# Four-branch attention and recurrence layer with mixture-of-experts feed-forward

A Trainium2 kernel in raw Bass, and a series of changes to it. Each change is traced through the code, then its result is given.

The kernel normalises the input, projects it, and computes four branches that gates merge before an output projection, a second normalisation and a feed-forward of 16 experts taken as 8 pairs. Weights arrive on the sync queue through a ring of 6 SBUF slots, each with its own semaphore in `w_ld`; the tensor engine writes products to `ps`, and the scalar and vector engines take them from there. In the expert stage `silus` applies `Silu` to PSUM tiles, the vector engine multiplies `hh` by the gate rows in `gbc`, and the output tiles are added into `hres`. All order between engines comes from explicit semaphore counts. Each pair uses twelve weight chunks: the slot guards release chunks 0 to 7 on `e_h1` and `e_h3`, and chunks 8 to 11 on `e_y`.

## The inputs

The reference program's inputs, by name, type and shape:

~~~text
x_prompt: float32 [1, 512, 1024]
x_sample: float32 [8, 1, 1024]
cache_k_a: float32 [1, 160, 128, 4, 64]
cache_v_a: float32 [1, 160, 128, 4, 64]
state_ret: float32 [1, 8, 4, 64, 64]
state_lru_h: float32 [1, 8, 256]
state_lru_conv: float32 [1, 8, 3, 256]
state_gla: float32 [1, 8, 4, 32, 64]
page_table: int32 [8, 16]
meta: float32 [16, 1024]
norm1: float32 [1, 1024]
w_in: float32 [1, 1024, 3088]
qn: float32 [1, 32]
kn: float32 [1, 32]
lam: float32 [1, 4, 32]
an: float32 [1, 64]
rn: float32 [1, 64]
conv_w: float32 [1, 4, 256]
conv_b: float32 [1, 256]
lru_wa: float32 [1, 4, 64, 64]
lru_ba: float32 [1, 256]
lru_wx: float32 [1, 4, 64, 64]
lru_bx: float32 [1, 256]
lru_lam: float32 [1, 256]
gla_w2: float32 [1, 16, 128]
gla_b: float32 [1, 128]
gn: float32 [1, 64]
w_branch: float32 [1, 4, 256, 1024]
w_merge: float32 [1, 1024, 4096]
b_merge: float32 [1, 4096]
w_out: float32 [1, 1024, 1024]
norm2: float32 [1, 1024]
rg_w: float32 [1, 1024, 4]
rg_b: float32 [1, 4]
re_w: float32 [1, 1024, 16]
re_b: float32 [1, 16]
ex_w1: float32 [1, 16, 1024, 256]
ex_w3: float32 [1, 16, 1024, 256]
ex_w2: float32 [1, 16, 256, 1024]
~~~

## The kernel

This version passes the check below. Parts that the changes do not touch are left out, as marked.

~~~python
from contextlib import ExitStack
import concourse.bass as bass
from concourse import mybir
F32 = mybir.dt.float32
I32 = mybir.dt.int32
ALU = mybir.AluOpType
ACT = mybir.ActivationFunctionType
X = mybir.AxisListType.X
P = 128
DM = 1024
KT = DM // P
META, SEQ, DEC = 16, 512, 8
L = META + SEQ
T = L + DEC
HT = T // 2
N = SEQ + DEC
HN = N // 2
NB = 5
TAIL = L - 4 * P
H = 4
PAST, PAGE = 2048, 128
PAGES = PAST // PAGE
HALF = PAGES // 2
SLOTS = PAGES + 1
XT = L + 2 * DEC
NV = 2
GROUPS = 64 // NV
NE = 16
PAIRS = NE // 2
RB = N // NB
WCH = 1280
RING = 6
EPS = 1e-6
LAM0 = 0.8 - 0.6
NEG = -1.0e30
C_ID, C_PERM, C_B32, C_B64, C_ONE = 0, 128, 256, 384, 512
C_SEL = 640
C_COS = C_SEL + 159
C_SIN = C_COS + T
C_DT = C_SIN + T
C_MASK = C_DT + H * L
C_DEC = C_MASK + 144
C_GAM = C_DEC + NB * H
C_NEW = C_GAM + 2
C_EPS = C_NEW + 1
C_W = C_EPS + 1
V_N1, V_N2, V_QN, V_KN, V_AN, V_RN, V_GN = 0, 8, 16, 17, 18, 19, 20
V_CW, V_CB, V_BA, V_BX, V_LL, V_GB, V_BM, V_RB = 22, 30, 32, 34, 36, 38, 39, 71
V_LAM, V_ST = 91, 219
V_WA = V_ST + 64
V_WX = V_WA + 256
V_RW = V_WX + 256
V_DA = V_RW + 160
V_G2 = V_DA + 128
V_W = V_G2 + 128
PROJ = (["AQ0", "AQ1", "AK0", "AK1", "V0", "V1", "V2", "V3", "AMS0", "AMS1", "AMS2", "AMS3",
# ... lines 57 to 63 left out
AT = {name: i for i, name in enumerate(PROJ)}
UNIT0 = AT["BK0"]
CHUNKS = ["AQ0", "AQ1", "AK0", "AK1", "V0", "V1", "V2", "V3", "BQ0", "BQ1", "BK0", "BK1",
          "BG0", "BG1", "CX0", "CX1", "CG0", "CG1", "DQ", "DK", "DV0", "DV1", "DR0", "DR1"]
N_IN = len(CHUNKS)
MERGES = [f"G{n}{m}" for n in "BC" for m in range(KT)] + [f"GD{m}" for m in range(KT)] + [f"GA{m}" for m in range(KT)]
BR = {"A": 0, "B": 2, "C": 4, "D": 6}
CH = CHUNKS + MERGES + ["DP0", "DP1"] + [f"WO{m}" for m in range(KT)]
CAT = {name: i for i, name in enumerate(CH)}
def program(nc, w_in, w_mg, w_dp, w_out, w_ex, xT_d, const_d, vec_d, ret0_d, gla0_d, kc, vc, pt, o):
    with ExitStack() as ctx:
        def sb(name, cols, dt=F32):
            return ctx.enter_context(nc.sbuf_tensor(name, [P, cols], dt))
        def sem(name):
            return ctx.enter_context(nc.semaphore(name))
        def scratch(name, shape):
            return nc.dram_tensor(name, shape, F32, kind="Internal").ap()
# ... lines 81 to 103 left out
        pts = ctx.enter_context(nc.sbuf_tensor("pts", [1, DEC * PAGES], I32))
        ps = ctx.enter_context(nc.psum_tensor("ps", [P, 8, 512], F32))
        def cc(at, n=1, rows=slice(0, P)):
            return cst[rows, at:at + n]
        def vv(at, n=1, rows=slice(0, P)):
            return vec[rows, at:at + n]
        def view(t, off, *dims):
            n = 1
            for d in dims:
                n *= d
            a = t[:, off:off + n]
            if len(dims) == 1:
                return a
            names = "abcd"[:len(dims)]
            return a.rearrange(f"p ({' '.join(names)}) -> p {' '.join(names)}", **dict(zip(names[1:], dims[1:])))
# ... lines 119 to 131 left out
        ptv = view(cst, C_COS, 2, N)
        kvv = view(kv, 0, SLOTS, 256)
        kvb = [kvv[:, 0:HALF, :], kvv[:, HALF:SLOTS, :]]
        asq, arr = view(tmp, 0, 4, T), view(tmp, 4 * T, 4, T)
        prb = view(tmp, 0, 2, 2, L)
        wtb = view(tmp, 4 * L, 2, NB, P)
        rot = view(qb, 0, 2, T)
        xc = view(qb, 2 * T, 2, T)
        atb = view(tmp, 0, 2, 512)
        kdv = view(tmp, 1024, NB, 256)
        rv = view(tmp, 2304, 2, DEC, 64)
        rs0 = view(qb, 0, 2, DEC, 64)
        rst = sgd[0:64, 2000:2256].rearrange("p (h v) -> p h v", h=H)
        bn, bsd = view(tmp, 0, 2, N), view(sgt, 0, 2, N)
        osq, osd = view(kv, 0, 2, N), view(kv, 2 * N, 2, N)
        rr, ri = view(tmp, 0, 2, T), view(tmp, 2 * T, 2, T)
        aa, th = view(tmp, 4 * T, 2, T), view(tmp, 6 * T, 2, T)
        xxs = view(small, 0, 2, DEC, 4)
        cst_out = view(small, 64, 2, 36)
        sc = small[:, 136:200]
        S = view(cst, C_DT, DEC, SLOTS, 8)
        W = view(cst, C_DT + 1088, DEC, SLOTS, 4)
        mx, sm = view(cst, C_DT + 1632, 64), view(cst, C_DT + 1696, 64)
        mxb, mx1 = cst[0:64, C_DT + 1760:C_DT + 1888], cst[0:64, C_DT + 1888:C_DT + 1889]
        Mb = view(cst, C_DT + 1900, DEC, 8)
        qbc = view(qb, 0, DEC, 256)
        qk8 = sgt[0:DEC, 0:512]
        vb = view(tmp, 0, 2, NV, XT)
        pbv = view(tmp, 2 * NV * XT, 2, NV, L)
        dg = view(sgd, 0, 2, T)
        das = sgt[0:16, 0:T]
        hres = view(tmp, 0, KT, N)
        sq = view(br, 0, KT, N)
        hh = view(br, 0, 4, N)
        gbc = view(br, 4 * N, 2, N)
        si, rstd = view(sgd, 0, 2, N), view(sgd, 2 * N, N)
        lg = view(sgd, 3 * N, NB, 20)
        gate = view(sgd, 3 * N + 100, NB, NE)
        rt = view(sgd, 3 * N + 180, 20, NB, 4)
        gT = sgt[0:NE, 0:N]
        w_ld = [sem(f"w_ld{i}") for i in range(RING)]
        ld_x, ld_c, ld_v, ld_pt, ld_g0 = sem("ld_x"), sem("ld_c"), sem("ld_v"), sem("ld_pt"), sem("ld_g0")
        ld_rs, ld_q = sem("ld_rs"), sem("ld_q")
        x_sq, x_used = sem("x_sq"), sem("x_used")
        xms, xsd, xn_ok = sem("xms"), sem("xsd"), sem("xn_ok")
        pj, pj_free = sem("pj"), sem("pj_free")
        a_sq, a_ok = sem("a_sq"), sem("a_ok")
        t8, t8_ev, s_qk, s_v = sem("t8"), sem("t8_ev"), sem("s_qk"), sem("s_v")
        sco, smx, sexp, scomb = sem("sco"), sem("smx"), sem("sexp"), sem("scomb")
        swt, swt_ev, sav, sav_ev = sem("swt"), sem("swt_ev"), sem("sav"), sem("sav_ev")
        rot_ok, conv_ok = sem("rot_ok"), sem("conv_ok")
        at_s, at_w, at_o, ob_ev = sem("at_s"), sem("at_w"), sem("at_o"), sem("ob_ev")
        kt_t, kd_ok, st_mm, st_ev = sem("kt_t"), sem("kd_ok"), sem("st_mm"), sem("st_ev")
        rs_ok, ro_mm, b_raw = sem("rs_ok"), sem("ro_mm"), sem("b_raw")
        b_cen, b_sq, br_ok = sem("b_cen"), sem("b_sq"), sem("br_ok")
        c_par, c_act, c_q, c_ok, c_out = sem("c_par"), sem("c_act"), sem("c_q"), sem("c_ok"), sem("c_out")
        mg, mg_used = sem("mg"), sem("mg_used")
        kv_ld = [sem("kv_ld0"), sem("kv_ld1")]
        k_used, v_used = sem("k_used"), sem("v_used")
        s_mx, s_mxt, s_mx1, s_mxm, s_sub, s_exp, s_sum, s_tot, s_w = [sem(f"smp{i}") for i in range(9)]
        s_av, a_raw, a_osq = sem("s_av"), sem("a_raw"), sem("a_osq")
        la_z, la_e, la_m, dg_in, s_dv = sem("la_z"), sem("la_e"), sem("la_m"), sem("dg_in"), sem("s_dv")
        vb_ld = [sem("vb_ld0"), sem("vb_ld1")]
        vb_s0, g_scan, g_st, g_p, g_mm = sem("vb_s0"), sem("g_scan"), sem("g_st"), sem("g_p"), sem("g_mm")
        d_raw, d_sq = sem("d_raw"), sem("d_sq")
        wo, wo_free, ld_x2 = sem("wo"), sem("wo_free"), sem("ld_x2")
        h_sq, n2, n2_sd, t_ok = sem("h_sq"), sem("n2"), sem("n2_sd"), sem("t_ok")
        lgm, r1, r2, g_ok, g_t, g_ev = sem("lgm"), sem("r1"), sem("r2"), sem("g_ok"), sem("g_t"), sem("g_ev")
        s_gate, gb_ld = sem("s_gate"), sem("gb_ld")
        e_h1, e_s, e_h3, e_t, e_h, e_y, e_acc = [sem(f"e_{k}") for k in ("h1", "s", "h3", "t", "h", "y", "acc")]
        dch, ach, pch, outs = sem("dch"), sem("ach"), sem("pch"), sem("outs")
        y_out = sem("y_out")
        kv0, ea_ok, rst_out, rs_out = sem("kv0"), sem("ea_ok"), sem("rst_out"), sem("rs_out")
        k_out, par, lam_e, c_st, d_sd = sem("k_out"), sem("par"), sem("lam_e"), sem("c_st"), sem("d_sd")
        block = ctx.enter_context(nc.Block())
        class Chain:
            def __init__(self, eng, s):
                self.eng, self.s, self.n = eng, s, 0
            def __call__(self, ins):
                self.n += 1
                ins.then_inc(self.s, 1)
                self.eng.wait_ge(self.s, self.n)
        def bank2(pair, w, base=0):
            return ps[:, 2 * pair + base:2 * pair + base + 2, 0:w]
        def fold(a, w):
            return a.rearrange("p (a b) -> p a b", a=2)
        POOL_OUTS = 4
        @block.sync
        def _(sp):
            def reader_done(c):
                name = CH[c]
                if name in MERGES and name[1] != "D":
                    sp.wait_ge(pj, AT["P" + name[1:]] + 1)
                elif name.startswith("DP"):
                    sp.wait_ge(pj, AT[f"PD{4 * int(name[2]) + 3}"] + 1)
                elif name.startswith("WO"):
                    sp.wait_ge(wo, int(name[2]) + 1)
                else:
                    sp.wait_ge(pj, AT[name] + 1)
            def chunk(c):
                name = CH[c]
                if c >= RING:
                    reader_done(c - RING)
                if name in CHUNKS:
                    src, n = w_in[c], 1024
                elif name in MERGES:
                    src, n = w_mg[c - N_IN], 1280
                elif name.startswith("DP"):
                    src, n = w_dp[int(name[2])], 1024
                else:
                    src, n = w_out[int(name[2])], 1024
                s = c % RING
                sp.dma_start(ring[:, s * WCH:s * WCH + n], src).then_inc(w_ld[s], 16)
            def cache(j):
                b, half, is_v = j % 16 // 2, j % 2, j // 16
                if j >= 2:
                    i = j - 2
                    sp.wait_ge(*((k_used, i + 1) if i < 16 else (v_used, i - 15)))
                if j == 0:
                    sp.wait_ge(ld_pt, 16)
                    sp.wait_ge(kv0, 1)
                src = vc if is_v else kc
                for g in range(HALF):
                    at = b * PAGES + half * HALF + g
                    page = sp.value_load(pts[0:1, at:at + 1], min_val=0, max_val=kc.shape[0] - 1)
                    sp.dma_start(kvb[half][:, g, :], src[bass.ds(page, 1), :, :].rearrange("a p c -> (a p) c"))\
                      .then_inc(kv_ld[half], 16)
                if half:
                    if j == 1:
                        sp.wait_ge(s_qk, 16)
                        sp.wait_ge(s_v, 16)
                    row = scr_v[b:b + 1, 0:256] if is_v else scr_qk[b:b + 1, 256:512]
                    sp.dma_start(kvb[1][0:1, HALF, :], row).then_inc(kv_ld[1], 16)
            def values(j):
                if j >= 2:
                    sp.wait_ge(g_p, j - 1)
                    sp.wait_ge(g_st, j - 1)
                else:
                    sp.wait_ge(s_dv, 16)
                    sp.wait_ge(br_ok, 2)
                for h in range(H):
                    src = scr_dv[h * 64 + j * NV:h * 64 + (j + 1) * NV, :]
                    sp.dma_start(vb[32 * h:32 * h + 32, j % 2, :, :], src.partition_broadcast(32))\
                      .then_inc(vb_ld[j % 2], 16)
            sp.dma_start(xraw, xT_d).then_inc(ld_x, 16)
            for c in range(RING):
                chunk(c)
            sp.dma_start(pts[0:1, :], pt).then_inc(ld_pt, 16)
            sp.dma_start(g0[:, :], gla0_d).then_inc(ld_g0, 16)
            c = RING
            while c < CAT["BG0"]:
                chunk(c)
                c += 1
            sp.wait_ge(xn_ok, 1)
            cache(0)
            cache(1)
            while c < CAT["GB0"]:
                chunk(c)
                c += 1
            sp.wait_ge(rot_ok, 4)
            sp.dma_start(rs0, ret0_d).then_inc(ld_rs, 16)
            sp.wait_ge(sav, 16)
            for h in range(H):
                sp.dma_start(rv[64 * (h % 2):64 * (h % 2) + 64, h // 2, :, :],
                             scr_v[:, 256 + h * 64:256 + h * 64 + 64].partition_broadcast(64)).then_inc(ld_rs, 16)
            while c < CAT["GC0"]:
                chunk(c)
                c += 1
            sp.wait_ge(br_ok, 2)
            sp.wait_ge(rs_out, 16)
            sp.dma_start(qbc, scr_qk[:, 0:256].partition_broadcast(P)).then_inc(ld_q, 16)
            for j in range(2, 18):
                cache(j)
                if j % 2 and c < CAT["GD2"]:
                    chunk(c)
                    c += 1
            values(0)
            values(1)
            for j in range(18, 32):
                while c < min(CAT["GD0"] + (j - 18) // 2 + 3, CAT["GA0"]):
                    chunk(c)
                    c += 1
                cache(j)
            for j in range(2, GROUPS):
                while c < min(CAT["GA0"] + (j - 2) // 4 + 4, len(CH)):
                    chunk(c)
                    c += 1
                values(j)
            while c < len(CH):
                chunk(c)
                c += 1
            sp.wait_ge(g_mm, GROUPS)
            sp.dma_start(hres, xT_d[:, :, META:T]).then_inc(ld_x2, 16)
            def expert(p, q):
                s = q % RING
                src = w_ex[p, q] if isinstance(p, int) else w_ex[bass.ds(p, 1), q, :, :].rearrange("a p n -> (a p) n")
                sp.dma_start(ring[:, s * WCH:s * WCH + 1024], src).then_inc(w_ld[s], 16)
            def second_half(p):
                for q in range(6, 12):
                    sp.wait_ge(e_h3 if q % 2 else e_h1, p * 4 + (q - 6) // 2 + 1)
                    expert(p, q)
            for q in range(6):
                sp.wait_ge(wo, q + 3)
                expert(0, q)
            with sp.Fori(0, PAIRS - 1) as p:
                second_half(p)
                sp.wait_ge(s_gate, 16)
                sp.wait_ge(e_h, p * 4)
                sp.dma_start(gbc, scr_gate[bass.ds(p * 2, 2), :].partition_broadcast(P)).then_inc(gb_ld, 16)
                for q in range(6):
                    if q < 2:
                        sp.wait_ge(e_h3 if q % 2 else e_h1, p * 4 + 4)
                    else:
                        sp.wait_ge(e_y, p * KT + 2 * q - 2)
                    expert(p + 1, q)
            second_half(PAIRS - 1)
            sp.wait_ge(e_h, 4 * (PAIRS - 1))
            sp.dma_start(gbc, scr_gate[2 * PAIRS - 2:2 * PAIRS, :].partition_broadcast(P)).then_inc(gb_ld, 16)
            for m in range(KT):
                sp.wait_ge(e_acc, KT * (PAIRS - 1) + m + 1)
                sp.dma_start(o["y"][:, m, :], hres[:, m, :]).then_inc(y_out, 16)
            sp.wait_ge(y_out, 16 * KT)
        @block.tensor
        def _(pe):
            def loaded(c):
                pe.wait_ge(w_ld[c % RING], 16 * (c // RING + 1))
            def wsl(c, k, n=P):
                s = c % RING * WCH
                return ring[:, s + k * P:s + k * P + n]
            def free(t):
                if t >= 2:
                    pe.wait_ge(pj_free, t - 1)
            def stat(name, lhsT, srcs, hw):
                t = AT[name]
                free(t)
                for h in range(2):
                    for i, s in enumerate(srcs):
                        mm = pe.matmul(ps[:, 2 * (t % 2) + h, 0:hw], lhsT, s[:, h * hw:(h + 1) * hw],
                                       start=(i == 0), stop=(i == len(srcs) - 1))
                mm.then_inc(pj, 1)
            def tiled(name, hw=HT, col0=0):
                t, c = AT[name], CAT[name]
                free(t)
                loaded(c)
                for h in range(2):
                    for k in range(KT):
                        mm = pe.matmul(ps[:, 2 * (t % 2) + h, 0:hw], wsl(c, k),
                                       xnv[:, k, col0 + h * hw:col0 + (h + 1) * hw], start=(k == 0), stop=(k == KT - 1))
                mm.then_inc(pj, 1)
            pe.wait_ge(ld_c, 16)
            for k in range(KT):
                pe.wait_ge(x_sq, k + 1)
                for h in range(2):
                    mm = pe.matmul(ps[:, 4 + h, 0:HT], cc(C_ONE, P), view(kv, (k % 2) * T, 2, HT)[:, h, :],
                                   start=(k == 0), stop=(k == KT - 1))
                mm.then_inc(xms, 1)
            pe.wait_ge(xn_ok, 1)
            pe.wait_ge(ld_v, 16)
            def values_tile(i):
                t, c = AT[f"V{i}"], CAT[f"V{i}"]
                free(t)
                loaded(c)
                for b in range(NB):
                    rows = min(P, T - b * P)
                    for k in range(KT):
                        mm = pe.matmul(ps[0:rows, 2 * (t % 2) + b // 4, (b % 4) * P:(b % 4 + 1) * P],
                                       xnv[:, k, b * P:b * P + rows], wsl(c, k), start=(k == 0), stop=(k == KT - 1))
                mm.then_inc(pj, 1)
            def scores(s):
                h, i = s // 4, s % 4
                n = META + P * (i + 1)
                if s >= 1:
                    pe.wait_ge(sexp, 2 * s)
                if n > 512:
                    pe.wait_ge(sav_ev, s - 1)
                for m in range(2):
                    r = slice(32 * ((2 * h + m) % 4), 32 * ((2 * h + m) % 4) + 32)
                    for a, b, bk, at in ((0, min(n, 512), 4 + m, 0), (512, n, 7, 256 + META * m)):
                        if a < b:
                            if bk == 7 and m:
                                pe.wait_ge(sco, 2 * s + 1)
                            mm = pe.matmul(ps[:, bk, at:at + b - a], aqk[r, h // 2, META + P * i:META + P * (i + 1)],
                                           aqk[r, 2 + h // 2, a:b], start=True, stop=True)
                    mm.then_inc(sco, 1)
            def wt_at(b):
                return (6, P * b) if b < 4 else (7, 0)
            def transposes(s):
                i = s % 4
                pe.wait_ge(scomb, s + 1)
                if s >= 1:
                    pe.wait_ge(swt_ev, s)
                if i == 3:
                    pe.wait_ge(sav_ev, s)
                for b in range(i + 2):
                    rows = P if b <= i else META
                    bk, c0 = wt_at(b)
                    mm = pe.transpose(ps[0:rows, bk, c0:c0 + P], prb[:, s % 2, 0, b * P:b * P + rows], ident)
                mm.then_inc(swt, 1)
            def weighted(s):
                h, i = s // 4, s % 4
                pe.wait_ge(swt_ev, s + 1)
                if s >= 1:
                    pe.wait_ge(sav_ev, s)
                if i == 2:
                    pe.wait_ge(sexp, 2 * s + 4)
                for b in range(i + 2):
                    rows = P if b <= i else META
                    mm = pe.matmul(ps[64 * (h % 2):64 * (h % 2) + 64, 7, 384:512], vt[0:rows, b, h * 64:h * 64 + 64],
                                   wtb[0:rows, s % 2, b, :], start=(b == 0), stop=(b == i + 1))
                mm.then_inc(sav, 1)
            def extras(name):
                s = AT[name] - UNIT0
                if s == 0:
                    pe.wait_ge(a_ok, 4)
                if 2 <= s < 18:
                    weighted(s - 2)
                if 1 <= s < 17:
                    transposes(s - 1)
                if 0 <= s < 16:
                    scores(s)
# ... lines 452 to 491 left out
            def ret_scores(u):
                h, j = units[u]
                rows, t0 = min(P, L - j * P), max(META, j * P)
                r = slice(64 * (h % 2), 64 * (h % 2) + 64)
                if u >= 2:
                    pe.wait_ge(at_w, u - 1)
                pe.matmul(ps[0:rows, 4 + u % 2, 0:L - t0], bqk[r, 2 + h // 2, j * P:j * P + rows],
                          bqk[r, h // 2, t0:L], start=True, stop=True).then_inc(at_s, 1)
            def ret_out(u):
                h, j = units[u]
                rows, t0 = min(P, L - j * P), max(META, j * P)
                pe.wait_ge(at_w, u + 1)
                pe.matmul(ps[64 * (h % 2):64 * (h % 2) + 64, 6 + h // 2, t0 - META:SEQ],
                          vt[0:rows, j, 256 + h * 64:256 + h * 64 + 64], atb[0:rows, u % 2, 0:L - t0],
                          start=(j == 0), stop=(j == NB - 1)).then_inc(at_o, 1)
# ... lines 507 to 543 left out
            def gate_tile(n, m):
                tiled(f"G{n}{m}", HN, META)
# ... lines 546 to 573 left out
            def sample_values(j):
                b, half = j // 2, j % 2
                ns = HALF + half
                pe.wait_ge(kv_ld[half], (128, 144)[half] * (DEC + b + 1))
                for s in range(ns):
                    for t in range(2):
                        mm = pe.matmul(ps[:, 4 + t, 256 + 2 * b:256 + 2 * b + 2], kvb[half][:, s, t * P:(t + 1) * P],
                                       W[:, b, half * HALF + s, 2 * t:2 * t + 2],
                                       start=(half == 0 and s == 0), stop=(half == 1 and s == ns - 1))
                mm.then_inc(v_used, 1)
# ... lines 584 to 594 left out
            def gla(j):
                pe.wait_ge(g_p, j + 1)
                for i in range(NV):
                    v = j * NV + i
                    g, v32 = v // 32, v % 32
                    lhsT = cst[:, C_SEL + 31 - v32:C_SEL + 31 - v32 + P]
                    pe.matmul(ps[:, 6 + g, 0:SEQ], lhsT, pbv[:, j % 2, i, 0:SEQ], start=(v32 == 0), stop=(v32 == 31))
                    mm = pe.matmul(ps[:, 4, g * DEC:(g + 1) * DEC], lhsT, pbv[:, j % 2, i, SEQ + 1:L:2],
                                   start=(v32 == 0), stop=(v32 == 31))
                mm.then_inc(g_mm, 1)
# ... lines 605 to 644 left out
            def pair_of_experts(p, first=False):
                def chunk_loaded(q):
                    pe.wait_ge(w_ld[q % RING], 16 * (len(CH) // RING + q // RING + 1) + p * 32)
# ... lines 648 to 658 left out
                if first:
# ... lines 660 to 664 left out
                    pe.wait_ge(g_ev, 1)
                pe.wait_ge(e_h, p * 4 + 4)
                for m in range(KT):
                    chunk_loaded(8 + m // 2)
# ... lines 669 to 680 left out
        def _(act):
# ... lines 682 to 699 left out
            def ready(name):
                act.wait_ge(pj, AT[name] + 1)
                return 2 * (AT[name] % 2)
            def pair(name, w):
                b = ready(name)
                return ps[:, b:b + 2, 0:w]
            def copy(name, dst, w, func=ACT.Copy, **kw):
                act.activation(fold(dst, w), pair(name, w), func, **kw).then_inc(pj_free, 1)
            def spread(name, dst, off=0, scale=1.0, smp=None):
                b = ready(name)
                act.activation(dst[:, off:off + HT], ps[:, b, 0:HT], ACT.Copy, scale=scale)
                act.activation(dst[:, off + HT:off + L], ps[:, b + 1, 0:L - HT], ACT.Copy, scale=scale)
                act.activation(smp, ps[:, b + 1, L - HT:HT], ACT.Copy, scale=scale).then_inc(pj_free, 1)
# ... lines 713 to 727 left out
            def wt_copy(s):
                i = s % 4
                act.wait_ge(swt, s + 1)
                if s >= 2:
                    act.wait_ge(sav, s - 1)
                act.activation(wtb[:, s % 2, 0:i + 1, :], ps[:, 6, 0:(i + 1) * P].rearrange("p (a b) -> p a b", b=P),
                               ACT.Copy)
                src = ps[0:META, 7, 0:P] if i == 3 else ps[0:META, 6, P * (i + 1):P * (i + 2)]
                act.activation(wtb[0:META, s % 2, i + 1, :], src, ACT.Copy).then_inc(swt_ev, 1)
# ... lines 737 to 819 left out
                copy(f"BVAR{t}", bsd[:, t, :], HN, ACT.Sqrt, bias=eps)
            act.wait_ge(c_par, 1)
            for t in range(2):
                copy(f"CR{t}", rr[:, t, :], HT, ACT.Sigmoid, bias=vv(V_BA + t))
            for t in range(2):
                copy(f"CI{t}", ri[:, t, :], HT, ACT.Sigmoid, bias=vv(V_BX + t))
            act.wait_ge(pj_free, AT["CI1"] + 1)
            for t in range(2):
                act.activation(aa[:, t, :], rr[:, t, :], ACT.Exp, scale=sc[:, 20 + t:21 + t])
                act.activation(th[:, t, :], rr[:, t, :], ACT.Tanh, scale=sc[:, 20 + t:21 + t]).then_inc(c_act, 1)
            act.wait_ge(c_q, 1)
            act.activation(rr[:, :, :], th[:, :, :], ACT.Sqrt, scale=-1.0).then_inc(c_act, 1)
            def merge(n, m, i):
                if i >= 2:
                    act.wait_ge(mg_used, i - 1)
                if i == 0:
                    act.wait_ge(br_ok, 1)
                copy(f"G{n}{m}", sgtv[:, i % 2, :], HN, ACT.Sigmoid, bias=vv(V_BM + 8 * "ABCD".index(n) + m))
                copy(f"P{n}{m}", ptv[:, i % 2, :], HN)
                act.wait_ge(pj_free, AT[f"P{n}{m}"] + 1)
                act.sem_inc(mg, 1)
            for i in range(2 * KT):
                merge("BC"[i // KT], i % KT, i)
            act.wait_ge(rst_out, 16)
            act.wait_ge(la_e, NV)
            for m in range(KT):
                if m == 1:
                    act.wait_ge(s_sub, 1)
                    act.activation(S[:, :, :, :], S[:, :, :, :], ACT.Exp).then_inc(s_exp, 1)
                copy(f"GD{m}", sgv[:, m, :], HN, ACT.Sigmoid, bias=vv(V_BM + 24 + m))
            act.wait_ge(v_used, 2 * DEC)
            for t in range(2):
                for hh_ in range(2):
                    r = slice(64 * hh_, 64 * hh_ + 64)
                    ins = act.activation(brv[r, t, SEQ:N], ps[r, 4 + t, 256 + hh_:256 + 2 * DEC:2], ACT.Copy)
                ins.then_inc(a_raw, 1)
            for t in range(2):
                act.wait_ge(a_raw, 2)
                act.activation(osq[:, t, :], brv[:, t, :], ACT.Square).then_inc(a_osq, 1)
            for t in range(2):
                copy(f"AOS{t}", osd[:, t, :], HN, ACT.Sqrt, bias=eps)
            for m in range(KT):
                merge("A", m, 2 * KT + m)
            act.wait_ge(g_mm, GROUPS)
            for g in range(2):
                act.activation(brv[:, 6 + g, 0:SEQ], ps[:, 6 + g, :], ACT.Copy)
                act.activation(brv[:, 6 + g, SEQ:N], ps[:, 4, g * DEC:(g + 1) * DEC], ACT.Copy).then_inc(d_raw, 1)
            act.wait_ge(d_raw, 2)
            act.wait_ge(br_ok, 3)
            for g in range(2):
                act.activation(osq[:, g, :], brv[:, 6 + g, :], ACT.Square).then_inc(d_sq, 1)
            copy("DOS", osd[:, 0, :], HN, ACT.Sqrt, bias=eps, scale=0.5)
            for m in range(KT):
                i = 3 * KT + m
                act.wait_ge(mg_used, i - 1)
                copy(f"PD{m}", ptv[:, i % 2, :], HN)
                act.wait_ge(pj_free, AT[f"PD{m}"] + 1)
                act.sem_inc(mg, 1)
            for m in range(KT):
                act.wait_ge(wo_free, m + 1)
                act.activation(sq[:, m, :], hres[:, m, :], ACT.Square).then_inc(h_sq, 1)
            act.wait_ge(n2, 1)
            act.activation(fold(rstd, HN), ps[:, 0:2, 0:HN], ACT.Sqrt, bias=eps, scale=1.0 / DM).then_inc(n2_sd, 1)
            act.wait_ge(r1, 1)
            act.activation(rt[0:RB, 0, :, :], rt[0:RB, 0, :, :], ACT.Exp).then_inc(r2, 1)
            act.wait_ge(r1, 2)
            act.activation(rt[0:RB, 1, :, 0:1], rt[0:RB, 1, :, 0:1], ACT.Exp).then_inc(r2, 1)
            def silus(p):
                for ef in range(4):
                    act.wait_ge(e_h1, p * 4 + ef + 1)
                    act.activation(fold(si[:, ef % 2, :], HN), ps[:, 0:2, 0:HN], ACT.Silu).then_inc(e_s, 1)
            for_first = 0
            silus(for_first)
            act.wait_ge(g_t, 1)
            act.activation(gT[:, 0:4 * RB], ps[0:NE, 4, 0:4 * RB], ACT.Copy)
            act.activation(gT[:, 4 * RB:N], ps[0:NE, 5, 0:RB], ACT.Copy).then_inc(g_ev, 1)
            act.wait_ge(g_ev, 1)
            act.dma_start(scr_gate[:, :], gT).then_inc(s_gate, 16)
            with act.Fori(1, PAIRS) as p:
                silus(p)
        @block.vector
        def _(dve):
            link = Chain(dve, dch)
            tt, ts, stt = dve.tensor_tensor, dve.tensor_scalar, dve.scalar_tensor_tensor
            dve.wait_ge(ld_v, 16)
            lv = view(vec, V_LAM, 2, 2, 32)
            lp = view(sgt, 0, 2, 32)
            link(tt(lp, lv[:, :, 0, :], lv[:, :, 1, :], ALU.mult))
            dve.tensor_reduce(sc[:, 1:3], lp, X, ALU.add).then_inc(par, 1)
            dve.wait_ge(lam_e, 1)
            link(tt(sc[:, 5:6], sc[:, 3:4], sc[:, 4:5], ALU.subtract))
            link(ts(sc[:, 0:1], sc[:, 5:6], LAM0, None, ALU.add))
            link(ts(sc[:, 22:23], vv(V_AN), 1.0 - LAM0, None, ALU.mult))
            link(ts(sc[:, 23:24], vv(V_QN), 32 ** -0.5, None, ALU.mult))
            dve.wait_ge(lam_e, 2)
            e, z, z2, q = sc[:, 26:28], sc[:, 28:30], sc[:, 30:32], sc[:, 32:34]
            link(ts(z, e, 2.0, None, ALU.add))
            link(dve.reciprocal(z, z))
            link(tt(z, z, e, ALU.mult))
            link(tt(z2, z, z, ALU.mult))
            link(ts(q, z2, 1.0 / 17, None, ALU.mult))
            for k in range(15, 1, -2):
                link(stt(q, q, 1.0 / k, z2, ALU.add, ALU.mult))
            link(stt(q, q, 1.0, z, ALU.add, ALU.mult))
            link(ts(z, vv(V_LL, 2), 0.0, 8.0, ALU.min, ALU.mult))
            stt(sc[:, 20:22], q, -16.0, z, ALU.mult, ALU.add).then_inc(c_par, 1)
            dve.wait_ge(xsd, 1)
            link(dve.reciprocal(view(kv, 0, T), view(kv, 0, T)))
            for k in range(KT):
                ins = stt(xnv[:, k, :], xraw[:, k, :], vv(V_N1 + k), view(kv, 0, T), ALU.mult, ALU.mult)
            ins.then_inc(xn_ok, 1)
            for i in range(4):
                dve.wait_ge(pj_free, AT[f"AMS{i}"] + 1)
                link(dve.reciprocal(arr[:, i, :], arr[:, i, :]))
                stt(aqk[:, i, :], aqk[:, i, :], sc[:, 23:24] if i < 2 else vv(V_KN), arr[:, i, :], ALU.mult, ALU.mult)\
                   .then_inc(a_ok, 1)
            def causal_max(s):
                i = s % 4
                n = META + P * (i + 1)
                for m in range(2):
                    dve.wait_ge(sco, 2 * s + m + 1)
                    main, nb = ps[:, 4 + m, :], sc[:, 8 + 2 * (s % 2) + m:9 + 2 * (s % 2) + m]
                    k = min(n, 512)
                    last = ps[:, 7, 256 + META * m:256 + META * (m + 1)]
                    link(tt(main[:, n - 144:k], main[:, n - 144:k], cc(C_MASK, k - n + 144), ALU.add))
                    if i < 3:
                        dve.tensor_reduce(nb, main[:, 0:k], X, ALU.max, negate=True).then_inc(smx, 1)
                    else:
                        dve.wait_ge(sco, 2 * s + 2)
                        link(tt(last, last, cc(C_MASK + P, META), ALU.add))
                        dve.tensor_reduce(sc[:, 38:39], main, X, ALU.max, negate=True)
                        link(dve.tensor_reduce(sc[:, 39:40], last, X, ALU.max, negate=True))
                        tt(nb, sc[:, 38:39], sc[:, 39:40], ALU.min).then_inc(smx, 1)
            def combine(s):
                i = s % 4
                n = META + P * (i + 1)
                dve.wait_ge(sexp, 2 * s + 2)
                r = sc[:, 16:18]
                sums = sc[:, 12 + 2 * (s % 2):14 + 2 * (s % 2)]
                if i == 3:
                    link(tt(sums, sums, sc[:, 36:38], ALU.add))
                link(dve.reciprocal(r, sums))
                link(tt(r[:, 1:2], r[:, 1:2], sc[:, 0:1], ALU.mult))
                link(ts(prb[:, s % 2, 1, 0:n], prb[:, s % 2, 1, 0:n], r[:, 1:2], None, ALU.mult))
                stt(prb[:, s % 2, 0, 0:n], prb[:, s % 2, 0, 0:n], r[:, 0:1], prb[:, s % 2, 1, 0:n], ALU.mult, ALU.subtract)\
                   .then_inc(scomb, 1)
            def av_copy(s):
                h, i = s // 4, s % 4
                dve.wait_ge(sav, s + 1)
                r = slice(64 * (h % 2), 64 * (h % 2) + 64)
                dve.tensor_copy(brv[r, h // 2, P * i:P * (i + 1)], ps[r, 7, 384:512]).then_inc(sav_ev, 1)
            def rotate(i):
                dve.wait_ge(pj_free, AT[f"ROT{i}"] + 1)
                link(tt(rot[:, i % 2, :], rot[:, i % 2, :], cc(C_SIN, T), ALU.mult))
                link(tt(bqk[:, i, :], bqk[:, i, :], cc(C_COS, T), ALU.mult))
                tt(bqk[:, i, :], bqk[:, i, :], rot[:, i % 2, :], ALU.add).then_inc(rot_ok, 1)
# ... lines 976 to 1082 left out
            def gla(j):
                v = vb[:, j % 2, :, :]
                dve.wait_ge(vb_s0, j + 1)
                link(tt(v, v, kx, ALU.mult))
                vf = v.rearrange("p a t -> p (a t)")
                link(dve.tensor_tensor_scan(vf, ea[:, :], vf, 0.0, ALU.mult, ALU.add))
                dve.sem_inc(g_scan, 1)
                if j >= 2:
                    dve.wait_ge(g_mm, j - 1)
                tt(pbv[:, j % 2, :, :], v[:, :, META:XT], qx, ALU.mult).then_inc(g_p, 1)
            def a_norm():
                for t in range(2):
                    dve.wait_ge(pj_free, AT[f"AOS{t}"] + 1)
                    link(dve.reciprocal(osd[:, t, :], osd[:, t, :]))
                    ins = stt(brv[:, t, :], brv[:, t, :], sc[:, 22:23], osd[:, t, :], ALU.mult, ALU.mult)
                ins.then_inc(br_ok, 1)
# ... lines 1099 to 1109 left out
            for m in range(KT):
                dve.wait_ge(wo, m + 1)
                b = 2 * (m % 4)
                tt(fold(hres[:, m, :], HN), fold(hres[:, m, :], HN), ps[:, b:b + 2, 0:HN], ALU.add).then_inc(wo_free, 1)
            dve.wait_ge(n2_sd, 1)
            link(dve.reciprocal(rstd, rstd))
            for m in range(KT):
                stt(tT[:, m, :], hres[:, m, :], vv(V_N2 + m), rstd, ALU.mult, ALU.mult).then_inc(t_ok, 1)
            dve.wait_ge(lgm, 1)
            R = slice(0, RB)
# ... lines 1120 to 1124 left out
            def first_of(oh, eq, c):
                link(dve.tensor_copy(oh[:, :, 0:1], eq[:, :, 0:1]))
                link(dve.tensor_copy(c, eq[:, :, 0:1]))
                for i in range(1, 4):
                    link(tt(oh[:, :, i:i + 1], eq[:, :, i:i + 1], c, ALU.is_gt))
                    link(tt(c, c, eq[:, :, i:i + 1], ALU.max))
# ... lines 1131 to 1163 left out
            with dve.Fori(0, PAIRS) as p:
                for ef in range(4):
# ... lines 1166 to 1168 left out
                    if ef == 3:
                        dve.wait_ge(gb_ld, p * 16 + 16)
                        for f in range(4):
                            dve.wait_ge(e_t, p * 4 + f + 1)
                            tt(hh[:, f, :], hh[:, f, :], gbc[:, f // 2, :], ALU.mult).then_inc(e_h, 1)
                for m in range(KT):
                    dve.wait_ge(e_y, p * KT + m + 1)
                    b = 4 + 2 * (m % 2)
                    if m == 0:
                        dve.wait_ge(wo_free, KT)
                    tt(fold(hres[:, m, :], HN), fold(hres[:, m, :], HN), ps[:, b:b + 2, 0:HN], ALU.add).then_inc(e_acc, 1)
        @block.gpsimd
        def _(pool):
# ... lines 1182 to 1191 left out
            pool.wait_ge(s_v, 16)
            pool.dma_start(o["v"][0:4 * P, :].rearrange("(b p) c -> p b c", p=P), vt[:, 0:4, 0:256]).then_inc(outs, 16)
            pool.dma_start(o["v"][4 * P:T, :], vt[0:T - 4 * P, 4, 0:256]).then_inc(outs, 16)
            pool.wait_ge(la_e, NV)
            for i in range(NV):
# ... lines 1197 to 1202 left out
            pool.wait_ge(c_out, 1)
            pool.dma_start(o["c"], cst_out).then_inc(outs, 16)
            def merge(i, n, m):
                pool.wait_ge(mg, i + 1)
                p_ = ptv[:, i % 2, :]
                g = sgv[:, m, :] if n == "D" else sgtv[:, i % 2, :]
                if i < KT:
                    pool.tensor_tensor(acc[:, m, :], g, p_, ALU.mult).then_inc(mg_used, 1)
                else:
                    link(pool.tensor_tensor(p_, g, p_, ALU.mult))
                    pool.tensor_tensor(acc[:, m, :], acc[:, m, :], p_, ALU.add).then_inc(mg_used, 1)
# ... lines 1214 to 1218 left out
            def fill(j):
                pool.wait_ge(vb_ld[j % 2], 64 * (j // 2 + 1))
                pool.tensor_copy(vb[:, j % 2, :, L:XT:2], view(g0, 0, 64, DEC)[:, j * NV:(j + 1) * NV, :]).then_inc(vb_s0, 1)
            def states(j):
                pool.wait_ge(g_scan, j + 1)
                pool.tensor_copy(gst[:, :, j * NV:(j + 1) * NV].rearrange("p n v -> p v n"), vb[:, j % 2, :, L - 1:XT:2])\
                    .then_inc(g_st, 1)
# ... lines 1226 to 1235 left out
            pool.wait_ge(g_st, GROUPS)
            pool.dma_start(o["gla"], gst).then_inc(outs, 16)
            for m in range(KT):
                merge(3 * KT + m, "D", m)
            for stored, n in ((k_out, 1), (rst_out, 1), (rs_out, 1), (outs, POOL_OUTS)):
                pool.wait_ge(stored, 16 * n)
def constants():
# ... lines 1243 to 1272 left out
_OUT = {"y": (P, KT, N), "k": (P, 2, T), "v": (T, 256), "ret_p": (64, H, 64), "ret_s": (P, 2, DEC, 64),
        "c": (P, 2, 36), "gla": (P, 1 + DEC, 64)}
def kernel(**inputs):
# ... lines 1276 to 1279 left out
    def cols(v):
        return np.ascontiguousarray(v.reshape(-1, P).T)
    def tiles(w):
        return w.reshape(KT, P, -1).transpose(1, 0, 2)
# ... lines 1284 to 1306 left out
    v[:, V_QN], v[:, V_KN] = np.tile(a["qn"][0], 4), np.tile(a["kn"][0], 4)
    v[:, V_AN], v[:, V_RN] = np.tile(a["an"][0], 2), np.tile(a["rn"][0], 2)
    v[:, V_GN], v[:, V_GN + 1] = np.tile(a["gn"][0][:32], 4), np.tile(a["gn"][0][32:], 4)
# ... lines 1310 to 1333 left out
    for name, arr in (("w_in", w_in), ("w_mg", w_mg), ("w_dp", w_dp), ("w_out", w_out), ("w_ex", w_ex), ("xT", xT),
# ... lines 1335 to 1338 left out
        args.append(nc.dram_tensor("in_" + name, arr.shape, mybir.dt.from_np(arr.dtype), kind="ExternalInput").ap())
    o = {k: nc.dram_tensor("out_" + k, s, F32, kind="ExternalOutput").ap() for k, s in _OUT.items()}
# ... lines 1341 to 1348 left out
    rs = r["ret_s"].reshape(2, 64, 2, DEC, 64).transpose(3, 2, 0, 1, 4).reshape(DEC, H, 64, 64)
    outs = (y[:SEQ][None], y[SEQ:][:, None], k[:L][None, None], vv_[:L][None, None],
            r["ret_p"].transpose(1, 0, 2)[None, None], c[:, 0][None, None], c[:, 9:12].T[None, None],
            g[:, 0].reshape(H, 32, 64)[None, None],
            k[L:][None, :, None], vv_[L:][None, :, None], rs[None], c[:, 1:9].T[None],
            c[:, 12:36].reshape(256, DEC, 3).transpose(1, 2, 0)[None],
            g[:, 1:].transpose(1, 0, 2).reshape(DEC, H, 32, 64)[None])
    return tuple(np.ascontiguousarray(t) for t in outs)
~~~

## The check

Each version is built for the chip and then run in the instruction-level simulator with its race detector on. The run must end, and the outputs must be finite and agree with the reference within bounds. A version can fail by a data race (a PSUM bank conflict among them), a semaphore race, a deadlock, NaN or inf, wrong values, a read of memory that it has not written, or a refusal by the build. The simulator fills memory that was never written with NaN and refuses most reads of bytes that still belong to an earlier tile.

## Change 1, to the kernel above

~~~diff
--- before.py
+++ after.py
@@ -336,7 +336,6 @@
             with sp.Fori(0, PAIRS - 1) as p:
                 second_half(p)
                 sp.wait_ge(s_gate, 16)
-                sp.wait_ge(e_h, p * 4)
                 sp.dma_start(gbc, scr_gate[bass.ds(p * 2, 2), :].partition_broadcast(P)).then_inc(gb_ld, 16)
                 for q in range(6):
                     if q < 2:
@@ -888,8 +887,7 @@
                 for ef in range(4):
                     act.wait_ge(e_h1, p * 4 + ef + 1)
                     act.activation(fold(si[:, ef % 2, :], HN), ps[:, 0:2, 0:HN], ACT.Silu).then_inc(e_s, 1)
-            for_first = 0
-            silus(for_first)
+            silus(0)
             act.wait_ge(g_t, 1)
             act.activation(gT[:, 0:4 * RB], ps[0:NE, 4, 0:4 * RB], ACT.Copy)
             act.activation(gT[:, 4 * RB:N], ps[0:NE, 5, 0:RB], ACT.Copy).then_inc(g_ev, 1)
~~~

The change drops the sync queue's `e_h` wait before the looped `gbc` load and passes 0 to `silus` directly instead of through `for_first`. Two things are to be checked: whether the remaining waits still order each load of `gbc` after the vector engine's multiplies by the previous pair's `gbc`, and whether `silus(0)` issues the same waits and activations as `silus(for_first)` did.

`gbc` is read by four vector-engine multiplies per pair, each with `.then_inc(e_h, 1)`. At p = 0 the dropped wait asked for 0. For p from 1 to 6 the load must follow an `e_h` count of 4p. On the tensor engine `pe.wait_ge(e_h, p * 4 + 4)` stands above `for m in range(KT)`, so the eight output tiles of pair p-1 start only once `e_h` is 4p. `e_y` counts those tiles: the vector engine takes tile m under `dve.wait_ge(e_y, p * KT + m + 1)`. In iteration p-1 the sync queue's last chunk, q = 5, waits for `e_y` at 8(p-1)+8 = 8p. It therefore reaches the next load after those multiplies are complete. The load for pair 7 keeps `sp.wait_ge(e_h, 4 * (PAIRS - 1))`, a count of 28.

`for_first` is a Python integer holding 0 and is passed straight on. Either call binds p = 0, waits for `e_h1` at 1, 2, 3 and 4, and issues four `Silu` activations that each add 1 to `e_s`. The instructions are identical.

Verdict: it passes the check.

Result: the version passed the check.

## Change 2, on top of change 1

~~~diff
--- before.py
+++ after.py
@@ -200,7 +200,6 @@
         s_gate, gb_ld = sem("s_gate"), sem("gb_ld")
         e_h1, e_s, e_h3, e_t, e_h, e_y, e_acc = [sem(f"e_{k}") for k in ("h1", "s", "h3", "t", "h", "y", "acc")]
         dch, ach, pch, outs = sem("dch"), sem("ach"), sem("pch"), sem("outs")
-        y_out = sem("y_out")
         kv0, ea_ok, rst_out, rs_out = sem("kv0"), sem("ea_ok"), sem("rst_out"), sem("rs_out")
         k_out, par, lam_e, c_st, d_sd = sem("k_out"), sem("par"), sem("lam_e"), sem("c_st"), sem("d_sd")
         block = ctx.enter_context(nc.Block())
@@ -336,6 +335,7 @@
             with sp.Fori(0, PAIRS - 1) as p:
                 second_half(p)
                 sp.wait_ge(s_gate, 16)
+                sp.wait_ge(e_h, p * 4)
                 sp.dma_start(gbc, scr_gate[bass.ds(p * 2, 2), :].partition_broadcast(P)).then_inc(gb_ld, 16)
                 for q in range(6):
                     if q < 2:
@@ -348,8 +348,8 @@
             sp.dma_start(gbc, scr_gate[2 * PAIRS - 2:2 * PAIRS, :].partition_broadcast(P)).then_inc(gb_ld, 16)
             for m in range(KT):
                 sp.wait_ge(e_acc, KT * (PAIRS - 1) + m + 1)
-                sp.dma_start(o["y"][:, m, :], hres[:, m, :]).then_inc(y_out, 16)
-            sp.wait_ge(y_out, 16 * KT)
+                sp.dma_start(o["y"][:, m, :], hres[:, m, :]).then_inc(outs, 16)
+            sp.wait_ge(outs, 16 * (KT + POOL_OUTS))
         @block.tensor
         def _(pe):
             def loaded(c):
~~~

The change restores the `e_h` wait before the looped `gbc` load, removes `y_out`, and has the `y` stores count on `outs`, with a final wait for both sets of stores. Two things are to be checked: whether gpsimd's wait for `16 * POOL_OUTS` on `outs` still stands for its own stores, and whether the sync queue's final count equals all increments made to `outs`.

Gpsimd puts four stores on `outs`: two of `o["v"]`, one of `o["c"]` and one of `o["gla"]`. In the version it starts from only these count, so 16 * 4 = 64 means that all four have landed. Now the sync queue's eight `y` stores add 16 each to the same semaphore. They are released by `e_acc`, and no line holds them until gpsimd has passed its wait. With `o["gla"]` still in flight and `outs` at 48, a `y` store can carry it to 64. The Trainium skill's page "DMA: Bandwidth & Descriptors" says that a count shared by transfers in flight does not tell which of them landed. Gpsimd's wait can be met by either store, which is a semaphore race.

The sync queue's final wait asks for 16 * (8 + 4) = 192, and 64 + 128 = 192 is every increment, so that place holds. On a chip no output would suffer, since gpsimd's wait ends its block and the sync queue holds for all twelve stores; the check's rule is broken all the same.

Verdict: it fails with a semaphore race.

Result: the version failed with a semaphore race.

~~~text
SemaphoreRace: SP (I-4159) increments semaphore 212:outs from 64 to 80 and is not ordered after Pool (I-9197)'s wait for it >= 64, which can be met by Pool (I-8943) (incremented it to 48), Pool (I-9156) (incremented it to 64) and also by Pool (I-9156) (incremented it to 64) and this update: on hardware the wait may pass after either.
~~~

## Change 3, to the kernel above

~~~diff
--- before.py
+++ after.py
@@ -336,7 +336,6 @@
             with sp.Fori(0, PAIRS - 1) as p:
                 second_half(p)
                 sp.wait_ge(s_gate, 16)
-                sp.wait_ge(e_h, p * 4)
                 sp.dma_start(gbc, scr_gate[bass.ds(p * 2, 2), :].partition_broadcast(P)).then_inc(gb_ld, 16)
                 for q in range(6):
                     if q < 2:
~~~

The change removes the sync queue's wait on `e_h` that stood before the `gbc` load inside the loop over pairs. Two things are to be checked: whether the `e_h1` and `e_h3` waits in `second_half` come only after the tensor engine has waited for the previous pair's `e_h`, and whether every multiply that reads `gbc` is finished before the next load overwrites it.

`second_half(p)` waits for `e_h1` and `e_h3` at 4p+1 to 4p+3. `silus(p)` takes four `e_h1` counts per pair, so counts above 4p belong to pair p. Chunk 8 goes into slot 2 behind `e_h1` at 4p+2, so that count is the one that reads pair p's chunk 2. The sync queue issued chunk 2 in iteration p-1, at q = 2, behind `e_y` at 8(p-1)+2. `e_y` counts the output tiles, and their loop stands below `pe.wait_ge(e_h, p * 4 + 4)`, which asks for 4p in pair p-1. `second_half(p)` therefore finishes only after the tensor engine has seen that count.

Four multiplies per pair read `gbc`, and each adds 1 to `e_h` on completion. Pair p's own four wait for `gb_ld` at 16p+16, which needs the very load in question, so until then `e_h` holds only the 4p of earlier pairs. A count of 4p means that every one of those reads is finished. At p = 0 the removed wait asked for 0, and the load after the loop keeps its wait for 28.

Verdict: it passes the check.

Result: the version passed the check.

## Change 4, to the kernel above

~~~diff
--- before.py
+++ after.py
@@ -333,11 +333,11 @@
             for q in range(6):
                 sp.wait_ge(wo, q + 3)
                 expert(0, q)
+            sp.wait_ge(s_gate, 16)
             with sp.Fori(0, PAIRS - 1) as p:
-                second_half(p)
-                sp.wait_ge(s_gate, 16)
                 sp.wait_ge(e_h, p * 4)
                 sp.dma_start(gbc, scr_gate[bass.ds(p * 2, 2), :].partition_broadcast(P)).then_inc(gb_ld, 16)
+                second_half(p)
                 for q in range(6):
                     if q < 2:
                         sp.wait_ge(e_h3 if q % 2 else e_h1, p * 4 + 4)
~~~

The change waits for `s_gate` once before the sync queue's loop and moves the `e_h` wait and the `gbc` load ahead of `second_half(p)`. Two things are to be checked: whether each load of `gbc` still follows the previous pair's multiplies that read it, and whether `s_gate` can reach 16 with only the first six chunks of pair 0 issued.

Each `gbc` load in the loop still stands directly behind `sp.wait_ge(e_h, p * 4)`. Four multiplies per pair add 1 each to `e_h`, and pair p's own four need this load through `gb_ld` at 16p+16. A count of 4p therefore means that the earlier pairs' reads are done, and this place holds.

`s_gate` gets its 16 from `act.dma_start(scr_gate[:, :], gT)`, which the scalar engine issues after `silus(for_first)`. That call waits for `e_h1` at 1, 2, 3 and 4. The slot guards show which chunk each count reads: slot 0 takes chunk 6 after count 1, and takes the next pair's chunk 0 after count 4. The fourth count thus reads chunk 6.

`CH` has 66 entries, 11 per slot, so `chunk_loaded(6)` asks `w_ld[0]` for 16 * (11 + 1 + 1) = 208. With chunk 0 of pair 0 loaded it stands at 192. Chunk 6 is issued in `second_half(0)`, now behind the `s_gate` wait. The sync queue waits for the scalar engine, which waits for the tensor engine, which waits for the sync queue: a deadlock.

Verdict: it deadlocks.

Result: the version deadlocked.

~~~text
DeadlockException: Deadlock detected!
simulate(): machine quiescent with 8 timeline(s) still parked — deadlock:
  Core 0: SP waits for ACT, ACT waits for PE, PE waits for SP.
  The program has branches, so an instruction said to be still to come may never run.
  Core 0: SP is stuck at I-4034 (RegisterMove, just after kernel.py:328): s_gate (Sem200) is 0 and must be >= 16. ACT I-7748 (DMACopy, kernel.py:897) would add 16, but comes 3 instructions after I-7743, where ACT is stuck.
  Core 0: ACT is stuck at I-7743 (Activation, kernel.py:890): e_h1 (Sem202) is 3 and must be >= 4. PE I-6765 (Matmult, kernel.py:656) would add 1, but comes 16 instructions after I-6749, where PE is stuck; 4 more instructions would add to it.
[cut]
~~~
